# A change to a kernel

A Trainium2 kernel in raw Bass. Each change is traced through the code before it is run; then its result is given, and at the end why.

## The inputs

From the reference program:

~~~python
D_MODEL = 2048
BATCH = 1
SEQ = 512
DEPTH = 1
CHUNK = 64
D_MIX = D_MODEL
D_RWKV = D_MIX // 2
RWKV_HEAD = 64
RWKV_HEADS = D_RWKV // RWKV_HEAD
D_CONV = D_MIX - D_RWKV
CONV_WIDTH = 3
D_IN = 3 * D_RWKV + 3 * D_CONV
LORA_DECAY = 64
LORA_AAA = 64
LORA_GATE = 160
GN_EPS = 64e-5
RMS_EPS = 1e-6
PEER_HEADS = 8
PEER_NKEYS = 128
PEER_EXPERTS = PEER_NKEYS * PEER_NKEYS
PEER_QDIM = 512
PEER_HALF = PEER_QDIM // 2
PEER_TOPK = 16
PEER_BLOCK = 128
kernel_name = "hymba_rwkv7_shortconv_peer_block"
_drawn_inputs = setup_inputs
def setup_inputs(seed: int = 0) -> dict:
    key = jax.random.key(seed)
    ks = jax.random.split(key, 32)
    f32 = jnp.float32
    L, D = DEPTH, D_MODEL
    def nrm(k, shape, scale):
        return jax.random.normal(k, shape, f32) * scale
    x = jax.random.normal(ks[0], (BATCH, SEQ, D), f32)
    norm_mix = 1.0 + nrm(ks[1], (L, D), 0.02)
    w_in = nrm(ks[2], (L, D, D_IN), D ** -0.5)
    mu_rkv = jax.random.uniform(ks[3], (L, 3 * D_RWKV), f32)
    mu_lora = jax.random.uniform(ks[4], (L, 3, D), f32)
    w0 = -3.0 + nrm(ks[5], (L, D_RWKV), 1.0)
    w1 = nrm(ks[6], (L, D, LORA_DECAY), D ** -0.5)
    w2 = nrm(ks[7], (L, LORA_DECAY, D_RWKV), 0.5 * LORA_DECAY ** -0.5)
    a0 = nrm(ks[8], (L, D_RWKV), 0.5)
    a1 = nrm(ks[9], (L, D, LORA_AAA), D ** -0.5)
    a2 = nrm(ks[10], (L, LORA_AAA, D_RWKV), 0.5 * LORA_AAA ** -0.5)
    g1 = nrm(ks[11], (L, D, LORA_GATE), D ** -0.5)
    g2 = nrm(ks[12], (L, LORA_GATE, D_RWKV), LORA_GATE ** -0.5)
    k_k = 0.85 + nrm(ks[13], (L, D_RWKV), 0.05)
    k_a = 1.0 + nrm(ks[14], (L, D_RWKV), 0.05)
    r_k = nrm(ks[15], (L, RWKV_HEADS, RWKV_HEAD), 0.1)
    gn_w = 1.0 + nrm(ks[16], (L, D_RWKV), 0.02)
    gn_b = nrm(ks[17], (L, D_RWKV), 0.02)
    conv_w = nrm(ks[18], (L, CONV_WIDTH, D_CONV), CONV_WIDTH ** -0.5)
    w_out = nrm(ks[19], (L, D_MIX, D), D_MIX ** -0.5)
    norm_ffn = 1.0 + nrm(ks[20], (L, D), 0.02)
    peer_wq = nrm(ks[21], (L, D, PEER_HEADS * PEER_QDIM), D ** -0.5)
    peer_keys = nrm(ks[22], (L, PEER_HEADS, 2, PEER_NKEYS, PEER_HALF), PEER_HALF ** -0.5)
    peer_u = nrm(ks[23], (L, PEER_EXPERTS, D), D ** -0.5)
    peer_v = nrm(ks[24], (L, PEER_EXPERTS, D), 0.05)
    norm_final = 1.0 + nrm(ks[25], (D,), 0.02)
    return {"x": x, "norm_mix": norm_mix, "w_in": w_in, "mu_rkv": mu_rkv, "mu_lora": mu_lora,
            "w0": w0, "w1": w1, "w2": w2, "a0": a0, "a1": a1, "a2": a2, "g1": g1, "g2": g2,
            "k_k": k_k, "k_a": k_a, "r_k": r_k, "gn_w": gn_w, "gn_b": gn_b, "conv_w": conv_w,
            "w_out": w_out, "norm_ffn": norm_ffn, "peer_wq": peer_wq, "peer_keys": peer_keys,
            "peer_u": peer_u, "peer_v": peer_v, "norm_final": norm_final}
def setup_inputs(seed=0):
    import zlib
    import numpy as np
    out = dict(_drawn_inputs(seed))
    spreads = {}
    factors = {'w1': 6.065,
     'w2': 6.091,
     'k_k': 5.28,
     'k_a': 3.438,
     'gn_w': 8.0,
     'gn_b': 8.0,
     'norm_ffn': 8.0,
     'peer_wq': 2.991,
     'peer_keys': 3.007,
     'peer_u': 3.329,
     'peer_v': 2.988,
     'norm_final': 2.724}
    for name, (base, spread) in spreads.items():
        noise = np.random.default_rng([zlib.crc32(name.encode()), seed]).standard_normal(out[name].shape)
        drawn = base * np.exp(spread * noise) if base else spread * noise
        out[name] = __import__('jax').numpy.asarray(drawn.astype(out[name].dtype))
    for name, factor in factors.items():
        out[name] = (out[name] * factor).astype(out[name].dtype)
    return out
~~~

## The kernel

This version passes the check below. Parts that the changes do not touch are left out, as marked.

~~~python
from contextlib import ExitStack
import concourse.bass as bass
from concourse import mybir
F32 = mybir.dt.float32
I32 = mybir.dt.int32
U32 = mybir.dt.uint32
ALU = mybir.AluOpType
ACT = mybir.ActivationFunctionType
AX_X = mybir.AxisListType.X
P = 128
T, D = 512, 2048
SPAN = 256
SPANS = T // SPAN
BLOCKS = SPAN // P
KT = D // P
CHUNK = 64
CHUNKS = SPAN // CHUNK
HALF = 64
D_RWKV = D // 2
PAIRS = D_RWKV // P
CONVS = D_RWKV // P
LEVELS = 6
W_TILES = 6 * PAIRS
LORA_W, LORA_A, LORA_G = 64, 64, 160
LORA = LORA_W + LORA_A + LORA_G
HEADS, HALVES, NKEYS, TOPK = 8, 2, 128, 16
SIDES = HEADS * HALVES
Q_TILES = 2 * SIDES
PICKS = HEADS * TOPK
RMS_EPS, GN_EPS = 1e-6, 64e-5
EXP_M_HALF = 0.6065306597126334
FAR = -3.0e38
GELU_C, GELU_S = 0.044715, 0.7978845608028654
# ... lines 34 to 41 left out
for _name, _n in (("ident", P), ("head_ones", P), ("head_mean", P), ("eye", CHUNK), ("before", CHUNK),
                  ("upto", CHUNK), ("low0", CHUNK), ("up", LEVELS * CHUNK), ("keep", SPAN), ("iota16", TOPK)):
    CON[_name] = (sum(n for _, n in CON.values()), _n)
N_CON = sum(n for _, n in CON.values())
# ... lines 46 to 51 stand in the diff
    def __len__(self):
        return len(self.names)
    def after(self, n, name):
        return n * len(self.names) + self.names.index(name) + 1
# ... lines 56 to 60 left out
NORM1 = Steps("mean_sq", "inv", "scaled")
NORM2 = Steps("sum0", "sum1", "sum2", "sum3", "mean_sq", "inv", "scaled")
PICKED = Steps("shifted", "expert_parts", "row", "row_f", "row_hot", "row_part", "row_expert", "col", "col_f", "col_hot",
               "col_part", "col_expert", "expert", "gate_sum", "gate_inv", "gates")
GELU = Steps("square", "cube", "inner", "half", "coef")
FIN = Steps("mean_sq", "inv", "out")
def scan_order():
    order = []
    for pair in range(CHUNKS // 2):
# ... lines 70 to 75 left out
        for c in both:
            order += [(c, name, 0) for name in ("rhs", "SA", "Y", "dS")]
    return order
# ... lines 79 to 85 stand in the diff
            return ctx.enter_context(nc.sbuf_tensor(name, shape, dt))
        def sem(name):
            return ctx.enter_context(nc.semaphore(name))
# ... lines 89 to 91 left out
        yT = sb("yT", [P, KT, SPAN])
        ring = sb("ring", [P, RING, D])
        gath = sb("gath", [P, GATHERS, D])
        acc = sb("acc", [P, BLOCKS, D])
        h2 = sb("h2", [P, BLOCKS, D])
        S_COLS = 33 * CHUNK * PAIRS
        S = sb("S", [P, S_COLS])
# ... lines 99 to 103 left out
        state = sb("state", [P, 2, PAIRS * CHUNK])
        ssq = sb("ssq", [P, 8])
        rstd = sb("rstd", [P, 8])
        pick_i = sb("pick_i", [P, BLOCKS, PICKS], I32)
        gates = sb("gates", [P, BLOCKS, PICKS])
        dots = sb("dots", [P, BLOCKS, PICKS])
        gel = sb("gel", [P, 2, PICKS])
        p_end = sb("p_end", [P, PAIRS, CHUNKS])
        banks = [ctx.enter_context(nc.psum_tensor(f"bank{i}", [P, 512], F32)) for i in range(8)]
        def v(name, i, n=1):
            return vec[:, VEC[name][0] + i:VEC[name][0] + i + n]
        def c_(name, i=0, n=None):
            o, w = CON[name]
            return con[:, o + i:o + i + (w if n is None else n)]
# ... lines 118 to 123 left out
        R_c, A_c, B_c, K_c, bonus = chan
# ... lines 125 to 138 left out
        B_t, K_t, V_t, L_T, LK_T, X, X_T, W_b, M_b = ([bufs[9 * q + i] for q in range(2)] for i in range(9))
        rhs_b, SA_b, sum_b = bufs[18:21]
        y_c = [wide[0][:, 0:SPAN], wide[1][:, 0:SPAN]]
# ... lines 142 to 155 stand in the diff
            return S[:, t0 - n:t0]
        top_s = take(BLOCKS * SIDES * TOPK).rearrange("p (b s k) -> p b s k", b=BLOCKS, s=SIDES)
        top_i = take(BLOCKS * SIDES * TOPK).bitcast(U32).rearrange("p (b s k) -> p b s k", b=BLOCKS, s=SIDES)
        cand_s = take(BLOCKS * PICKS).rearrange("p (b n) -> p b n", b=BLOCKS)
        cand_i = take(BLOCKS * PICKS).bitcast(U32).rearrange("p (b n) -> p b n", b=BLOCKS)
# ... lines 161 to 167 stand in the diff
        p1 = p0 + 2 * PICKS * TOPK
        top_f = S[:, p1:p1 + SIDES * TOPK]
# ... lines 170 to 172 left out
        e_2 = S[:, p1 + 640:p1 + 640 + PICKS]
        g_e = S[:, p1 + 768:p1 + 768 + PICKS]
# ... lines 175 to 180 stand in the diff
        ring_ready = [sem(f"ring_ready{i}") for i in range(RING)]
        ring_used = sem("ring_used")
        norm_act, norm_dve = sem("norm_act"), sem("norm_dve")
        turned = sem("turned")
        turned_out = sem("turned_out")
        lora_split = sem("lora_split")
        lora_mm, lora_act = sem("lora_mm"), sem("lora_act")
        tile_out = sem("tile_out")
        z_mm, z_act = sem("z_mm"), sem("z_act")
        exp_act = sem("exp_act")
        mix = sem("mix")
# ... lines 192 to 198 stand in the diff
        res_loaded = sem("res_loaded")
        norm2_act, norm2_dve = sem("norm2_act"), sem("norm2_dve")
        turned2, turned2_out = sem("turned2"), sem("turned2_out")
        score_mm, score_out = sem("score_mm"), sem("score_out")
        pick = sem("pick")
        pick_act = sem("pick_act")
        gathered = [sem(f"gathered{i}") for i in range(GATHERS)]
        row_used = sem("row_used")
# ... lines 207 to 212 stand in the diff
        TK_SIDE = 5 * BLOCKS
        TK_HEAD = 6 * BLOCKS
# ... lines 215 to 228 left out
        def side_after(span, side):
            return span * PICK_SPAN + (side + 1) * TK_SIDE + (side // 2) * TK_HEAD
# ... lines 231 to 244 stand in the diff
        block = ctx.enter_context(nc.Block())
        @block.sync
        def _(sp):
# ... lines 248 to 258 stand in the diff
                sp.dma_start(lora_cur, A["lora_in"]).then_inc(lora_loaded, 16)
                for i in range(W_TILES):
                    m, slot, _ = ring_item(span, i)
                    if m >= RING:
                        sp.wait_ge(ring_used, m - RING + 1)
                    sp.dma_start(ring[:, slot, :], A["w_in"][i]).then_inc(ring_ready[slot], 16)
                m, slot, _ = ring_item(span, W_TILES)
                sp.wait_ge(ring_used, m - RING + 1)
                sp.dma_start(ring[:, slot, :], A["g2"]).then_inc(ring_ready[slot], 16)
                for k in range(KT):
                    m, slot, _ = ring_item(span, W_TILES + 1 + k)
                    sp.wait_ge(ring_used, m - RING + 1)
                    sp.dma_start(ring[:, slot, :], A["w_out"][k * P:(k + 1) * P, :]).then_inc(ring_ready[slot], 16)
# ... lines 272 to 291 stand in the diff
            def tile(span, i, item, rhs, n):
                _, slot, ready = ring_item(span, item)
                if i >= 4:
                    pe.wait_ge(*tile_taken(span, i - 4))
                pe.wait_ge(ring_ready[slot], ready)
# ... lines 297 to 300 left out
            def turn(src, sem_in, ready, done):
# ... lines 302 to 309 left out
            def pair_mm(bank, lhsT, rhs, terms=1):
                for h in range(PAIRS):
                    for q in range(2):
                        rows = slice(q * HALF, (q + 1) * HALF)
# ... lines 314 to 317 left out
            for span in range(SPANS):
# ... lines 319 to 362 left out
                for i, (c, name, l) in enumerate(ORDER):
                    q = c % 2
                    n = span * CHUNKS + c
                    ts = slice(c * CHUNK, (c + 1) * CHUNK)
# ... lines 367 to 369 left out
                    def cols(buf):
                        return lambda h, _=0: buf[:, h * CHUNK:(h + 1) * CHUNK]
                    def chn(buf):
                        return lambda h, _=0: buf[:, h, ts]
                    def eye(h, par):
# ... lines 375 to 387 left out
                    elif name == "RB_T":
                        mm = pair_mm(bank, [chn(B_c)], [chn(R_c)])
# ... lines 390 to 396 stand in the diff
                        pe.wait_ge(*scan_done(span, c, "W", l))
                        if l > 1:
                            pe.wait_ge(*scan_done(span, c, "X_T", l - 1))
                        mm = pair_mm(bank, [cols(X_T[q])], [cols(W_b[q])])
                    elif name == "X_T":
                        pe.wait_ge(*scan_done(span, c, "W", l))
# ... lines 403 to 470 left out
                pe.wait_ge(turned2_out, NB8 * (span + 1))
                pe.wait_ge(res_loaded, 16 * 4 * (span + 1))
# ... lines 473 to 475 left out
                        scores(i // 2 - 1)
# ... lines 477 to 482 stand in the diff
                    act.wait_ge(x_loaded, 16 * BLOCKS * (span + 1))
                    if span:
                        act.wait_ge(turned2_out, NB8 * span)
                    act.activation(yT[:, 8 * b:8 * b + 8, :], x_in[:, b, :].rearrange("p (k t) -> p k t", k=8),
                                   ACT.Square, accum_out=ssq[:, b:b + 1]).then_inc(norm_act, 1)
# ... lines 488 to 523 left out
                for i, (c, name, l) in enumerate(ORDER):
# ... lines 525 to 528 left out
                    src = banks[i % 8][:, :]
                    if name == "Y":
                        dst = yT[:, 0:PAIRS, c * CHUNK:(c + 1) * CHUNK]
                        src = src.rearrange("p (h t) -> p h t", h=PAIRS)
                    else:
                        dst = {"B_t": B_t[q], "K_t": K_t[q], "V_t": V_t[q], "W": W_b[q], "rhs": rhs_b, "SA": SA_b}[name]
# ... lines 535 to 540 stand in the diff
                    act.activation(y_sq[h % 2], y_c[h % 2], ACT.Square).then_inc(outn_act, 1)
                    act.wait_ge(var_mm, n + 1)
# ... lines 543 to 549 stand in the diff
                    b, k4 = divmod(n, 4)
                    act.wait_ge(turned2, span * NB8 + n + 1)
                    act.activation(hT_v[:, 4 * k4:4 * k4 + 4, PAD + b * P:PAD + (b + 1) * P],
                                   banks[n][:, :].rearrange("p (k t) -> p k t", k=4), ACT.Copy).then_inc(turned2_out, 1)
                def score_copy(s):
# ... lines 555 to 558 left out
                    act.activation(sc[s % 2], banks[4 + s % 2][:, 0:SPAN].rearrange("p (b n) -> p b n", b=BLOCKS),
                                   ACT.Copy).then_inc(score_out, 1)
                for i in range(Q_TILES):
                    act.wait_ge(ring_used, span * RING_PER_SPAN + W_TILES + 1 + KT + i + 1)
                    if i >= 4:
                        act.wait_ge(score_mm, span * SIDES + (i - 4) // 2 + 1)
                    act.activation(q_T[i % 4], banks[i % 4][:, 0:SPAN], ACT.Copy).then_inc(tile_out, 1)
# ... lines 566 to 586 stand in the diff
                n = [start]
                def step(ins):
                    n[0] += 1
                    ins.then_inc(signal, 1)
# ... lines 591 to 596 stand in the diff
            dve.wait_ge(zeroed, 2)
            for span in range(SPANS):
                step = chain(lora_split, 4 * span)
                dve.wait_ge(lora_loaded, 16 * (span + 1))
                for j, (c0, c1) in enumerate(((0, 64), (64, 128), (128, LORA))):
# ... lines 602 to 607 stand in the diff
                step = chain(norm_dve, span * BLOCKS * len(NORM1))
# ... lines 609 to 615 left out
                for n in range(NB8):
                    b, k4 = divmod(n, 4)
                    dve.wait_ge(turned, span * NB8 + n + 1)
                    gain = v("norm_mix", 4 * k4, 4).unsqueeze(2).to_broadcast([P, 4, P])
# ... lines 620 to 625 stand in the diff
                    if h == 0:
                        dve.wait_ge(lora_mm, 3 * (span + 1))
                    dve.wait_ge(z_act, 2 * n + 1)
# ... lines 629 to 634 stand in the diff
                        dve.wait_ge(*tile_taken(span, 3 * h + j))
# ... lines 636 to 651 stand in the diff
                    step(dve.tensor_tensor(kk, kk_raw, nrm, ALU.mult))
                    step(dve.tensor_tensor(kk_sq, kk, sig_a, ALU.mult))
                    step(dve.tensor_tensor(B_c[:, h, :], kk_sq, e_n, ALU.mult))
# ... lines 655 to 660 stand in the diff
                    n = span * CONVS + t
                    i = 3 * PAIRS + 3 * t
                    bx, bb = (i + 1) % 4, (i + 2) % 4
# ... lines 664 to 713 stand in the diff
                    dve.wait_ge(mean_mm, n + 1)
# ... lines 715 to 718 left out
                    step(dve.tensor_scalar(y_t[2], y_t[1], v("gn_w", h), v("gn_b", h), ALU.mult, ALU.add))
# ... lines 720 to 741 stand in the diff
                    dve.wait_ge(score_out, span * SIDES + s + 1)
                    src = sc[s % 2]
# ... lines 744 to 749 left out
                    for b in range(BLOCKS):
# ... lines 751 to 756 stand in the diff
                    for b in range(BLOCKS):
# ... lines 758 to 766 left out
                    for b in range(BLOCKS):
# ... lines 768 to 773 stand in the diff
                    top = cand_s[:, b, 0:PICKS:TOPK].unsqueeze(2).to_broadcast([P, HEADS, TOPK])
# ... lines 775 to 792 left out
                    dve.wait_ge(pick_act, span * BLOCKS + b + 1)
                    step(dve.tensor_reduce(g_s, kview(g_e), AX_X, ALU.add))
                    step(dve.reciprocal(g_r, g_s))
# ... lines 796 to 863 stand in the diff
                        if table == "peer_u":
                            pool.wait_ge(pick, picked(span, b, "expert"))
                        for k in range(PICKS):
                            slot = rows % GATHERS
# ... lines 868 to 888 left out
    lora = np.concatenate([np.asarray(inp[n], f)[0] for n in ("w1", "a1", "g1")], axis=1)
# ... lines 890 to 899 left out
    head = np.kron(np.eye(2), np.ones((HALF, HALF)))
# ... lines 901 to 925 left out
    A = {n: nc.dram_tensor("in_" + n, a.shape, F32, kind="ExternalInput").ap() for n, a in arrays.items()}
# ... lines 927 to 930 left out
~~~

## The check

Each version is built for the chip and then run in the instruction-level simulator with its race detector on. The run must end, and the outputs must be finite and agree with the reference within bounds. A version can fail by a data race, a semaphore race, a deadlock, NaN or inf, wrong values, a read of memory that it has not written, or a refusal by the build. The simulator fills memory that was never written with NaN and refuses most reads of bytes that still belong to an earlier tile. The race detector takes semaphore waits and drains, with what follows from them, as order. Queue order serves between TensorE's matmuls and transposes, except in the row-tile case below; on another engine it does not order a compute instruction's write after an earlier compute instruction's read, whatever the distance. It also counts as data races, when nothing orders them, two engines on one PSUM bank and 32-partition quadrant, reads included; two matmuls from different row tiles of one tiling mode into one bank and quadrant; and two Pool instructions in which different Q7 cores both read or both write the same 16 partitions, the cores being counted from each operand's start partition. A wait on an engine's compute instruction covers its earlier compute instructions. Most reads of SBUF or PSUM bytes last written under another tensor's name are refused, padding included.

## Change 1, to the kernel above

~~~diff
--- before.py
+++ after.py
@@ -46,6 +46,10 @@
 RING = 3
 RING_PER_SPAN = W_TILES + 1 + KT + Q_TILES
 GATHERS = 4
+ROWS_SPAN = BLOCKS * 2 * PICKS
+ROWS = {"lora": 8, "turn": 8, "head": 10, "conv": 9, "scan": 88, "outn": 4, "w_out": 40, "side": 11, "norm2": 8}
+assert ROWS["lora"] + ROWS["turn"] + PAIRS * ROWS["head"] + CONVS * ROWS["conv"] + ROWS["scan"] == ROWS_SPAN // 2
+assert PAIRS * ROWS["outn"] + ROWS["w_out"] + ROWS["norm2"] + SIDES * ROWS["side"] == ROWS_SPAN // 2
 class Steps:
     def __init__(self, *names):
         self.names = list(names)
@@ -79,7 +83,22 @@
 ORDER = scan_order()
 BY_ACT = ("B_t", "K_t", "V_t", "W", "rhs", "SA", "Y")
 ACT_STEPS = [s for s in ORDER if s[1] in BY_ACT]
-DVE_STEPS = [s for s in ORDER if s[1] not in BY_ACT]
+def dve_ops():
+    ops = []
+    for c, name, l in ORDER:
+        if name in BY_ACT:
+            if name == "W" and l < LEVELS - 1:
+                ops.append(("mask", c, "M", l + 1))
+            continue
+        ops.append(("take", c, name, l))
+        if name == "L_T":
+            ops += [("mask", c, "M", 0), ("eye", c, "X_T", 0), ("mask", c, "M", 1)]
+        elif name == "L":
+            ops.append(("eye", c, "L", 0))
+        elif name == "dS":
+            ops.append(("decay", c, "dS", 0))
+    return ops
+DVE_OPS = dve_ops()
 def hymba(nc, A):
     with ExitStack() as ctx:
         def sb(name, shape, dt=F32):
@@ -142,14 +161,14 @@
         y_sq = [wide[2][:, 0:SPAN], wide[3][:, 0:SPAN]]
         y_sd = [wide[4][:, 0:SPAN], wide[5][:, 0:SPAN]]
         y_t = [wide[6 + i][:, 0:SPAN] for i in range(4)]
-        x_res = S[:, 0:BLOCKS * D].rearrange("p (b d) -> p b d", b=BLOCKS)
+        x_mid = S[:, 0:BLOCKS * D].rearrange("p (b d) -> p b d", b=BLOCKS)
         gain_f = S[:, BLOCKS * D:(BLOCKS + 1) * D]
         keys = S[:, (BLOCKS + 1) * D:(BLOCKS + 3) * D].rearrange("p (s k n) -> p s k n", s=SIDES, k=2)
         q0 = (BLOCKS + 3) * D
         q_T = [S[:, q0 + i * SPAN:q0 + (i + 1) * SPAN] for i in range(4)]
         sc = [S[:, q0 + 4 * SPAN + i * SPAN:q0 + 4 * SPAN + (i + 1) * SPAN].rearrange("p (b n) -> p b n", b=BLOCKS)
               for i in range(2)]
-        t0 = 0
+        t0 = q0 + 6 * SPAN
         def take(n):
             nonlocal t0
             t0 += n
@@ -161,7 +180,7 @@
         rest = take(BLOCKS * NKEYS).rearrange("p (b n) -> p b n", b=BLOCKS)
         cand = take(BLOCKS * TOPK * TOPK).rearrange("p (b n) -> p b n", b=BLOCKS)
         cand2 = take(BLOCKS * TOPK * TOPK).rearrange("p (b n) -> p b n", b=BLOCKS)
-        assert t0 <= BLOCKS * D
+        assert t0 <= S_COLS
         p0 = BLOCKS * D
         hot = S[:, p0:p0 + PICKS * TOPK]
         hot_v = S[:, p0 + PICKS * TOPK:p0 + 2 * PICKS * TOPK]
@@ -175,6 +194,8 @@
         g_s = S[:, p1 + 896:p1 + 896 + HEADS]
         g_r = S[:, p1 + 912:p1 + 912 + HEADS]
         assert p1 + 920 <= q0
+        fin_junk = yT[:, 0:KT // 2, :]
+        gain_last = yT[:, KT // 2:KT, :].rearrange("p k t -> p (k t)")
         consts_in = sem("consts_in")
         x_loaded = sem("x_loaded")
         lora_loaded = sem("lora_loaded")
@@ -192,7 +213,7 @@
         sums_mm, sqrt_act = sem("sums_mm"), sem("sqrt_act")
         conv = sem("conv")
         pad_set, pad_saved = sem("pad_set"), sem("pad_saved")
-        scan_mm, scan_act, scan_dve, scan_pool = sem("scan_mm"), sem("scan_act"), sem("scan_dve"), sem("scan_pool")
+        scan_mm, scan_act, scan_dve = sem("scan_mm"), sem("scan_act"), sem("scan_dve")
         mean_mm, var_mm, gate_mm = sem("mean_mm"), sem("var_mm"), sem("gate_mm")
         outn, outn_act = sem("outn"), sem("outn_act")
         wout_mm = sem("wout_mm")
@@ -207,6 +228,7 @@
         gelu, gelu_act = sem("gelu"), sem("gelu_act")
         fin_dve, fin_act = sem("fin_dve"), sem("fin_act")
         fin_gain = sem("fin_gain")
+        acc_set = sem("acc_set")
         stored = sem("stored")
         zeroed = sem("zeroed")
         NB8 = BLOCKS * 4
@@ -231,14 +253,7 @@
         def scan_done(span, c, name, l=0):
             if name in BY_ACT:
                 return scan_act, span * len(ACT_STEPS) + ACT_STEPS.index((c, name, l)) + 1
-            extra = sum(1 for s in DVE_STEPS[:DVE_STEPS.index((c, name, l)) + 1] if s[1] in ("L", "dS"))
-            total = len(DVE_STEPS) + sum(1 for s in DVE_STEPS if s[1] in ("L", "dS"))
-            return scan_dve, span * total + DVE_STEPS.index((c, name, l)) + 1 + extra
-        def pool_done(span, c, l):
-            pair, q = divmod(c, 2)
-            per_pair = 2 * (LEVELS + 1)
-            n = span * (CHUNKS // 2) * per_pair + pair * per_pair
-            return n + (2 * (q + 1) if l == 0 else 4 + 2 * (l - 1) + q + 1)
+            return scan_dve, span * len(DVE_OPS) + max(i for i, o in enumerate(DVE_OPS) if o[1:] == (c, name, l)) + 1
         def ring_item(span, i):
             m = span * RING_PER_SPAN + i
             return m, m % RING, 16 * (m // RING + 1)
@@ -248,11 +263,18 @@
             sp.dma_start(con[:, :], A["consts"]).then_inc(consts_in, 16)
             sp.dma_start(vec[:, :], A["vecs"]).then_inc(consts_in, 16)
             sp.dma_start(w2a2[:, :], A["w2a2"]).then_inc(consts_in, 16)
+            def gain_and_store(span, front):
+                sp.wait_ge(ring_used, front * RING_PER_SPAN + W_TILES + 1 + KT)
+                sp.dma_start(gain_last, A["norm_final"].partition_broadcast(P)).then_inc(fin_gain, 16)
+                for b in range(BLOCKS):
+                    n = span * BLOCKS + b
+                    sp.wait_ge(fin_dve, FIN.after(n, "out"))
+                    sp.dma_start(A["out"][n * P:(n + 1) * P, :], acc[:, b, :]).then_inc(stored, 16)
             for span in range(SPANS):
                 rows = slice(span * SPAN, (span + 1) * SPAN)
                 if span:
                     sp.wait_ge(pick, span * PICK_SPAN)
-                    sp.wait_ge(pick_act, span * BLOCKS)
+                    sp.wait_ge(acc_set, span * BLOCKS)
                 xs = A["x"][rows, :].rearrange("(b p) d -> b p d", p=P)
                 for b in range(BLOCKS):
                     sp.dma_start(x_in[:, b, :], xs[b]).then_inc(x_loaded, 16)
@@ -272,20 +294,16 @@
                     if k == 0:
                         sp.wait_ge(outn, (span + 1) * PAIRS * len(OUTN))
                         for b in range(BLOCKS):
-                            sp.dma_start(x_res[:, b, :], xs[b]).then_inc(res_loaded, 16)
+                            sp.dma_start(x_mid[:, b, :], xs[b]).then_inc(res_loaded, 16)
                         sp.dma_start(gain_f, A["norm_ffn"].partition_broadcast(P)).then_inc(res_loaded, 16)
                         sp.dma_start(keys, A["keys"]).then_inc(res_loaded, 16)
                 for i in range(Q_TILES):
                     m, slot, _ = ring_item(span, W_TILES + 1 + KT + i)
                     sp.wait_ge(ring_used, m - RING + 1)
                     sp.dma_start(ring[:, slot, :], A["wq"][i]).then_inc(ring_ready[slot], 16)
-                sp.wait_ge(row_used, span * BLOCKS * 2 * PICKS + BLOCKS * PICKS)
-                sp.dma_start(h2[:, 1, :], A["norm_final"].partition_broadcast(P)).then_inc(fin_gain, 16)
-                for b in range(BLOCKS):
-                    n = span * BLOCKS + b
-                    sp.wait_ge(fin_dve, FIN.after(n, "out"))
-                    sp.dma_start(A["out"][n * P:(n + 1) * P, :], acc[:, b, :]).then_inc(stored, 16)
-            sp.wait_ge(stored, 16 * SPANS * BLOCKS)
+                if span:
+                    gain_and_store(span - 1, span)
+            gain_and_store(SPANS - 1, SPANS - 1)
         @block.tensor
         def _(pe):
             pe.wait_ge(consts_in, 48)
@@ -390,7 +408,7 @@
                     elif name == "RK_T":
                         mm = pair_mm(bank, [chn(K_c)], [chn(R_c)])
                     elif name == "W":
-                        pe.wait_ge(scan_pool, pool_done(span, c, l))
+                        pe.wait_ge(*scan_done(span, c, "M", l))
                         pe.wait_ge(*scan_done(span, c, "X" if l > 1 else "L", l - 1 if l > 1 else 0))
                         mm = pair_mm(bank, [cols(M_b[q])], [cols(X[q])])
                     elif name == "X":
@@ -477,6 +495,21 @@
                 scores(SIDES - 1)
         @block.scalar
         def _(act):
+            def gelu_tanhs(span):
+                for b in range(BLOCKS):
+                    n = span * BLOCKS + b
+                    act.wait_ge(gelu, GELU.after(n, "inner"))
+                    act.activation(gel[:, 0, :], gel[:, 0, :], ACT.Tanh, scale=GELU_S).then_inc(gelu_act, 1)
+            def final_roots(span):
+                for b in range(BLOCKS):
+                    n = span * BLOCKS + b
+                    act.wait_ge(row_used, span * ROWS_SPAN + (BLOCKS + b + 1) * PICKS)
+                    if b:
+                        act.wait_ge(fin_act, 2 * n)
+                    act.activation(fin_junk, acc[:, b, :].rearrange("p (k t) -> p k t", t=SPAN), ACT.Square,
+                                   accum_out=ssq[:, 4 + b:5 + b]).then_inc(fin_act, 1)
+                    act.wait_ge(fin_dve, FIN.after(n, "mean_sq"))
+                    act.activation(rstd[:, 4 + b:5 + b], ssq[:, 6 + b:7 + b], ACT.Sqrt).then_inc(fin_act, 1)
             act.wait_ge(consts_in, 48)
             for span in range(SPANS):
                 for b in range(BLOCKS):
@@ -535,6 +568,8 @@
                     if i < 4:
                         act.wait_ge(pad_saved, span + 1)
                     act.activation(dst, src, ACT.Copy).then_inc(scan_act, 1)
+                if span:
+                    gelu_tanhs(span - 1)
                 for h in range(PAIRS):
                     n = span * PAIRS + h
                     act.wait_ge(outn, OUTN.after(n, "center"))
@@ -543,7 +578,7 @@
                     act.activation(y_sd[h % 2], banks[2 + h % 2][:, 0:SPAN], ACT.Sqrt, bias=v("eps", 1)).then_inc(outn_act, 1)
                 for b in range(BLOCKS):
                     act.wait_ge(norm2_dve, NORM2.after(span * BLOCKS + b, "sum3"))
-                    act.activation(h2[:, b, :], acc[:, b, :], ACT.Square, accum_out=ssq[:, b:b + 1]).then_inc(norm2_act, 1)
+                    act.activation(h2[:, b, :], x_mid[:, b, :], ACT.Square, accum_out=ssq[:, b:b + 1]).then_inc(norm2_act, 1)
                     act.wait_ge(norm2_dve, NORM2.after(span * BLOCKS + b, "mean_sq"))
                     act.activation(rstd[:, b:b + 1], ssq[:, 2 + b:3 + b], ACT.Sqrt).then_inc(norm2_act, 1)
                 for n in range(NB8):
@@ -566,21 +601,18 @@
                     if i % 2 == 0 and i:
                         score_copy(i // 2 - 1)
                 score_copy(SIDES - 1)
+                if span:
+                    final_roots(span - 1)
                 for b in range(BLOCKS):
                     act.wait_ge(pick, picked(span, b, "shifted"))
                     act.activation(g_e, g_e, ACT.Exp).then_inc(pick_act, 1)
-                for b in range(BLOCKS):
-                    n = span * BLOCKS + b
-                    act.wait_ge(gelu, GELU.after(n, "inner"))
-                    act.activation(gel[:, 0, :], gel[:, 0, :], ACT.Tanh, scale=GELU_S).then_inc(gelu_act, 1)
-                for b in range(BLOCKS):
-                    n = span * BLOCKS + b
-                    act.wait_ge(row_used, span * BLOCKS * 2 * PICKS + (BLOCKS + b + 1) * PICKS)
-                    if b:
-                        act.wait_ge(fin_act, 2 * n)
-                    act.activation(h2[:, 0, :], acc[:, b, :], ACT.Square, accum_out=ssq[:, 4 + b:5 + b]).then_inc(fin_act, 1)
-                    act.wait_ge(fin_dve, FIN.after(n, "mean_sq"))
-                    act.activation(rstd[:, 4 + b:5 + b], ssq[:, 6 + b:7 + b], ACT.Sqrt).then_inc(fin_act, 1)
+                if span:
+                    act.wait_ge(stored, 16 * BLOCKS * span)
+                act.wait_ge(norm2_dve, NORM2.after(span * BLOCKS + BLOCKS - 1, "sum3"))
+                for b in range(BLOCKS):
+                    act.activation(acc[:, b, :], x_mid[:, b, :], ACT.Copy).then_inc(acc_set, 1)
+            gelu_tanhs(SPANS - 1)
+            final_roots(SPANS - 1)
         @block.vector
         def _(dve):
             def chain(signal, start):
@@ -591,6 +623,61 @@
                     dve.wait_ge(signal, n[0])
                 step.count = n
                 return step
+            def by_head(ap):
+                return ap.rearrange("p (h t) -> p h t", h=PAIRS)
+            def each_head(name):
+                return c_(name).unsqueeze(1).to_broadcast([P, PAIRS, CHUNK])
+            def row(r):
+                slot, n = r % GATHERS, r // GATHERS
+                span, r_span = divmod(r, ROWS_SPAN)
+                table, b, k = r_span // (BLOCKS * PICKS), r_span // PICKS % BLOCKS, r_span % PICKS
+                dve.wait_ge(gathered[slot], 16 * (n + 1))
+                if table == 0:
+                    ins = dve.tensor_tensor_reduce(gath[:, slot, :], gath[:, slot, :], h2[:, b, :], 1.0, 0.0,
+                                                   ALU.mult, ALU.add, dots[:, b, k:k + 1])
+                else:
+                    if r_span == BLOCKS * PICKS:
+                        dve.wait_ge(acc_set, BLOCKS * (span + 1))
+                    dve.wait_ge(row_used, r)
+                    ins = dve.scalar_tensor_tensor(out=acc[:, b, :], in0=gath[:, slot, :], scalar=gates[:, b, k:k + 1],
+                                                   in1=acc[:, b, :], op0=ALU.mult, op1=ALU.add)
+                ins.then_inc(row_used, 1)
+            next_row = 0
+            def rows(count):
+                nonlocal next_row
+                for _ in range(count):
+                    row(next_row)
+                    next_row += 1
+            def between(span, count):
+                if span:
+                    rows(count)
+            def rows_over(span, i, n, count):
+                if span:
+                    rows((i + 1) * count // n - i * count // n)
+            def gelus(span):
+                dve.wait_ge(row_used, span * ROWS_SPAN + BLOCKS * PICKS)
+                for b in range(BLOCKS):
+                    n = span * BLOCKS + b
+                    step = chain(gelu, n * len(GELU))
+                    x, g0, g1 = dots[:, b, :], gel[:, 0, :], gel[:, 1, :]
+                    step(dve.tensor_tensor(g0, x, x, ALU.mult))
+                    step(dve.tensor_tensor(g1, g0, x, ALU.mult))
+                    step(dve.scalar_tensor_tensor(out=g0, in0=g1, scalar=GELU_C, in1=x, op0=ALU.mult, op1=ALU.add))
+                    dve.wait_ge(gelu_act, n + 1)
+                    step(dve.scalar_tensor_tensor(out=g1, in0=g0, scalar=1.0, in1=x, op0=ALU.add, op1=ALU.mult))
+                    step(dve.scalar_tensor_tensor(out=gates[:, b, :], in0=g1, scalar=0.5, in1=gates[:, b, :],
+                                                  op0=ALU.mult, op1=ALU.mult))
+            def final(span):
+                for b in range(BLOCKS):
+                    n = span * BLOCKS + b
+                    step = chain(fin_dve, n * len(FIN))
+                    dve.wait_ge(fin_act, 2 * n + 1)
+                    step(dve.tensor_scalar(ssq[:, 6 + b:7 + b], ssq[:, 4 + b:5 + b], 1.0 / D, RMS_EPS, ALU.mult, ALU.add))
+                    dve.wait_ge(fin_act, 2 * n + 2)
+                    step(dve.reciprocal(rstd[:, 6 + b:7 + b], rstd[:, 4 + b:5 + b]))
+                    dve.wait_ge(fin_gain, 16 * (span + 1))
+                    step(dve.scalar_tensor_tensor(out=acc[:, b, :], in0=acc[:, b, :], scalar=rstd[:, 6 + b:7 + b],
+                                                  in1=gain_last, op0=ALU.mult, op1=ALU.mult))
             dve.wait_ge(consts_in, 48)
             dve.memset(state[:, 0, :], 0.0).then_inc(zeroed, 1)
             dve.memset(h_pad[:, :, :], 0.0).then_inc(zeroed, 1)
@@ -602,6 +689,7 @@
                     mu = v("mu_lora", j * KT, KT).unsqueeze(2).to_broadcast([P, KT, c1 - c0])
                     step(dve.tensor_tensor(lora_prev[:, :, c0:c1], lora_cur[:, :, c0:c1], mu, ALU.mult))
                 step(dve.tensor_tensor(lora_cur, lora_cur, lora_prev, ALU.subtract))
+                rows_over(span, 0, 1, ROWS["lora"])
                 if span:
                     dve.wait_ge(ring_used, span * RING_PER_SPAN)
                 dve.tensor_copy(hT_v[:, :, 0:PAD], h_pad[:, :, :]).then_inc(pad_set, 1)
@@ -620,6 +708,7 @@
                     dve.tensor_tensor(hT_v[:, 4 * k4:4 * k4 + 4, PAD + b * P:PAD + (b + 1) * P],
                                       banks[n][:, :].rearrange("p (k t) -> p k t", k=4), gain, ALU.mult)\
                        .then_inc(turned_out, 1)
+                    rows_over(span, n, NB8, ROWS["turn"])
                 step = chain(mix, span * PAIRS * len(MIX))
                 for h in range(PAIRS):
                     n = span * PAIRS + h
@@ -629,6 +718,7 @@
                     step(dve.tensor_scalar(lw, sig_w, -EXP_M_HALF, None, ALU.mult))
                     step(dve.tensor_tensor_scan(lp, c_("keep"), lw, 0.0, ALU.mult, ALU.add))
                     step(dve.tensor_tensor(lm, lp, lw, ALU.subtract))
+                    between(span, 1)
                     outs = (r_s, k_s, yT[:, h, :])
                     for j in range(3):
                         src = raw[h % 2][j]
@@ -636,16 +726,19 @@
                         step(dve.tensor_tensor(diff, src[:, PAD - 1:PAD - 1 + SPAN], src[:, PAD:PAD + SPAN], ALU.subtract))
                         step(dve.scalar_tensor_tensor(out=outs[j], in0=diff, scalar=v("mu_rkv", j * PAIRS + h),
                                                       in1=src[:, PAD:PAD + SPAN], op0=ALU.mult, op1=ALU.add))
+                        between(span, 2)
                     step(dve.tensor_scalar(kk_raw, k_s, v("k_k", h), None, ALU.mult))
                     step(dve.tensor_tensor(kk_sq, kk_raw, kk_raw, ALU.mult))
                     dve.wait_ge(z_act, 2 * n + 2)
                     step(dve.tensor_scalar(a_gain, sig_a, 1.0, v("k_a", h), ALU.subtract, ALU.mult))
                     step(dve.scalar_tensor_tensor(out=k_new, in0=a_gain, scalar=1.0, in1=k_s, op0=ALU.add, op1=ALU.mult))
                     step(dve.scalar_tensor_tensor(out=rk, in0=r_s, scalar=v("r_k", h), in1=k_new, op0=ALU.mult, op1=ALU.mult))
+                    between(span, 1)
                     dve.wait_ge(exp_act, 3 * n + 3)
                     step(dve.tensor_tensor(R_c[:, h, :], r_s, e_p, ALU.mult))
                     step(dve.tensor_tensor(K_c[:, h, :], k_new, e_n, ALU.mult))
                     step(dve.tensor_copy(p_end[:, h, :], e_p[:, CHUNK - 1:SPAN:CHUNK]))
+                    between(span, 1)
                     dve.wait_ge(sqrt_act, n + 1)
                     step(dve.tensor_scalar(nrm, nrm, 1e-12, None, ALU.max))
                     step(dve.reciprocal(nrm, nrm))
@@ -655,6 +748,7 @@
                     step(dve.scalar_tensor_tensor(out=A_c[:, h, :], in0=kk, scalar=-1.0, in1=e_m, op0=ALU.mult, op1=ALU.mult))
                     dve.wait_ge(sums_mm, n + 1)
                     step(dve.tensor_tensor(bonus[:, h, :], banks[6][:, 0:SPAN], yT[:, h, :], ALU.mult))
+                    between(span, ROWS["head"] - 9)
                 assert step.count[0] == (span + 1) * PAIRS * len(MIX)
                 step = chain(conv, span * CONVS * len(CONV))
                 for t in range(CONVS):
@@ -664,50 +758,55 @@
                     dve.wait_ge(*tile_taken(span, i))
                     dve.wait_ge(ring_used, span * RING_PER_SPAN + 3 * PAIRS + 3 * t + 2)
                     step(dve.tensor_tensor(u_c, banks[bx][:, 0:WID], c_raw, ALU.mult))
+                    between(span, 3)
                     step(dve.tensor_scalar(conv_o[0], u_c[:, 0:SPAN], v("conv_w", t), None, ALU.mult))
                     step(dve.scalar_tensor_tensor(out=conv_o[1], in0=u_c[:, 1:1 + SPAN], scalar=v("conv_w", CONVS + t),
                                                   in1=conv_o[0], op0=ALU.mult, op1=ALU.add))
                     step(dve.scalar_tensor_tensor(out=conv_o[2], in0=u_c[:, 2:2 + SPAN], scalar=v("conv_w", 2 * CONVS + t),
                                                   in1=conv_o[1], op0=ALU.mult, op1=ALU.add))
+                    between(span, 3)
                     dve.wait_ge(ring_used, span * RING_PER_SPAN + 3 * PAIRS + 3 * t + 3)
                     step(dve.tensor_tensor(yT[:, PAIRS + t, :], banks[bb][:, PAD:PAD + SPAN], conv_o[2], ALU.mult))
+                    between(span, ROWS["conv"] - 6)
                 dve.tensor_copy(h_pad[:, :, :], hT_v[:, :, SPAN:SPAN + PAD]).then_inc(pad_saved, 1)
                 dve.wait_ge(pad_saved, span + 1)
-                total = len(DVE_STEPS) + sum(1 for s in DVE_STEPS if s[1] in ("L", "dS"))
-                step = chain(scan_dve, span * total)
-                wide_mask = lambda name: c_(name).unsqueeze(1).to_broadcast([P, PAIRS, CHUNK])
-                r3 = lambda ap: ap.rearrange("p (h t) -> p h t", h=PAIRS)
-                for i, (c, name, l) in enumerate(ORDER):
-                    if name in BY_ACT:
-                        continue
+                step = chain(scan_dve, span * len(DVE_OPS))
+                for i, (what, c, name, l) in enumerate(DVE_OPS):
+                    rows_over(span, i, len(DVE_OPS), ROWS["scan"])
                     q, n = c % 2, span * CHUNKS + c
                     ts = slice(c * CHUNK, (c + 1) * CHUNK)
-                    dve.wait_ge(scan_mm, span * len(ORDER) + i + 1)
-                    src = banks[i % 8][:, :]
-                    if name == "L_T":
-                        if c >= 2:
-                            dve.wait_ge(scan_pool, pool_done(span, c - 2, LEVELS - 1))
-                        step(dve.tensor_tensor(r3(L_T[q]), r3(src), wide_mask("before"), ALU.mult))
+                    if what == "mask":
+                        if l > 1:
+                            dve.wait_ge(scan_mm, span * len(ORDER) + ORDER.index((c, "W", l - 1)) + 1)
+                        mask = c_("up", l * CHUNK, CHUNK).unsqueeze(1).to_broadcast([P, PAIRS, CHUNK])
+                        step(dve.tensor_tensor(by_head(M_b[q]), by_head(L_T[q]), mask, ALU.mult))
+                        continue
+                    if what == "eye":
+                        src, dst = (M_b[q], X_T[q]) if name == "X_T" else (X[q], X[q])
+                        step(dve.tensor_tensor(by_head(dst), by_head(src), each_head("eye"), ALU.add))
+                        continue
+                    if what == "decay":
+                        end = p_end[:, :, c:c + 1].to_broadcast([P, PAIRS, CHUNK])
+                        step(dve.tensor_tensor(by_head(state[:, (n + 1) % 2, :]), by_head(sum_b), end, ALU.mult))
+                        continue
+                    k = ORDER.index((c, name, l))
+                    dve.wait_ge(scan_mm, span * len(ORDER) + k + 1)
+                    src = banks[k % 8][:, :]
+                    if name in ("L_T", "LK_T"):
+                        step(dve.tensor_tensor(by_head((L_T if name == "L_T" else LK_T)[q]), by_head(src),
+                                               each_head("before"), ALU.mult))
                     elif name == "L":
-                        step(dve.tensor_tensor(r3(X[q]), r3(src), wide_mask("low0"), ALU.mult))
-                        step(dve.tensor_tensor(r3(X[q]), r3(X[q]), wide_mask("eye"), ALU.add))
-                    elif name == "LK_T":
-                        step(dve.tensor_tensor(r3(LK_T[q]), r3(src), wide_mask("before"), ALU.mult))
-                    elif name == "RB_T":
-                        step(dve.tensor_tensor(B_c[:, :, ts], r3(src), wide_mask("upto"), ALU.mult))
-                    elif name == "RK_T":
-                        step(dve.tensor_tensor(K_c[:, :, ts], r3(src), wide_mask("upto"), ALU.mult))
-                    elif name == "X":
-                        step(dve.tensor_tensor(X[q], src, X[q], ALU.add))
-                    elif name == "X_T":
-                        if l == 1:
-                            dve.wait_ge(scan_pool, pool_done(span, c, 0))
-                        step(dve.tensor_tensor(X_T[q], src, X_T[q], ALU.add))
+                        step(dve.tensor_tensor(by_head(X[q]), by_head(src), each_head("low0"), ALU.mult))
+                    elif name in ("RB_T", "RK_T"):
+                        step(dve.tensor_tensor((B_c if name == "RB_T" else K_c)[:, :, ts], by_head(src),
+                                               each_head("upto"), ALU.mult))
+                    elif name in ("X", "X_T"):
+                        dst = (X if name == "X" else X_T)[q]
+                        step(dve.tensor_tensor(dst, src, dst, ALU.add))
                     elif name == "dS":
-                        end = p_end[:, :, c:c + 1].to_broadcast([P, PAIRS, CHUNK])
                         step(dve.tensor_tensor(sum_b, src, state[:, n % 2, :], ALU.add))
-                        step(dve.tensor_tensor(r3(state[:, (n + 1) % 2, :]), r3(sum_b), end, ALU.mult))
-                assert step.count[0] == (span + 1) * total
+                if span:
+                    gelus(span - 1)
                 step = chain(outn, span * PAIRS * len(OUTN))
                 for h in range(PAIRS):
                     n = span * PAIRS + h
@@ -720,22 +819,23 @@
                     step(dve.tensor_tensor(y_t[3], y_t[2], bonus[:, h, :], ALU.add))
                     dve.wait_ge(gate_mm, n + 1)
                     step(dve.tensor_tensor(yT[:, h, :], y_t[3], banks[4 + h % 2][:, 0:SPAN], ALU.mult))
-                if span:
-                    dve.wait_ge(stored, 16 * BLOCKS * span)
+                    between(span, ROWS["outn"])
+                between(span, ROWS["w_out"])
                 step = chain(norm2_dve, span * BLOCKS * len(NORM2))
                 dve.wait_ge(res_loaded, 16 * 4 * (span + 1))
                 dve.wait_ge(ring_used, span * RING_PER_SPAN + W_TILES + 1 + KT)
                 for b in range(BLOCKS):
                     for n in range(4):
                         cs = slice(n * 512, (n + 1) * 512)
-                        step(dve.tensor_tensor(acc[:, b, cs], banks[4 * b + n][:, :], x_res[:, b, cs], ALU.add))
+                        step(dve.tensor_tensor(x_mid[:, b, cs], banks[4 * b + n][:, :], x_mid[:, b, cs], ALU.add))
                     n = span * 2 * BLOCKS + 2 * b
                     dve.wait_ge(norm2_act, n + 1)
                     step(dve.tensor_scalar(ssq[:, 2 + b:3 + b], ssq[:, b:b + 1], 1.0 / D, RMS_EPS, ALU.mult, ALU.add))
                     dve.wait_ge(norm2_act, n + 2)
                     step(dve.reciprocal(rstd[:, 2 + b:3 + b], rstd[:, b:b + 1]))
-                    step(dve.scalar_tensor_tensor(out=h2[:, b, :], in0=acc[:, b, :], scalar=rstd[:, 2 + b:3 + b],
+                    step(dve.scalar_tensor_tensor(out=h2[:, b, :], in0=x_mid[:, b, :], scalar=rstd[:, 2 + b:3 + b],
                                                   in1=gain_f, op0=ALU.mult, op1=ALU.mult))
+                    between(span, ROWS["norm2"] // BLOCKS)
                 step = chain(pick, span * PICK_SPAN)
                 eights = (slice(0, 8), slice(8, 16))
                 for s in range(SIDES):
@@ -751,6 +851,7 @@
                         step(dve.max_index(top_i[:, b, s, 0:8], top_s[:, b, s, 0:8], src[:, b, :]))
                     for b in range(BLOCKS):
                         step(dve.max_index(top_i[:, b, s, 8:16], top_s[:, b, s, 8:16], rest[:, b, :]))
+                    between(span, ROWS["side"])
                     if s % 2 == 0:
                         continue
                     hs = slice((s // 2) * TOPK, (s // 2) * TOPK + 8), slice((s // 2) * TOPK + 8, (s // 2 + 1) * TOPK)
@@ -768,6 +869,8 @@
                         step(dve.max_index(cand_i[:, b, hs[0]], cand_s[:, b, hs[0]], cand[:, b, :]))
                     for b in range(BLOCKS):
                         step(dve.max_index(cand_i[:, b, hs[1]], cand_s[:, b, hs[1]], cand2[:, b, :]))
+                if span:
+                    final(span - 1)
                 dve.wait_ge(score_mm, span * SIDES + SIDES)
                 kview = lambda ap: ap.rearrange("p (h k) -> p h k", h=HEADS)
                 for b in range(BLOCKS):
@@ -796,68 +899,13 @@
                     step(dve.tensor_tensor(kview(gates[:, b, :]), kview(g_e),
                                            g_r.unsqueeze(2).to_broadcast([P, HEADS, TOPK]), ALU.mult))
                 assert step.count[0] == (span + 1) * PICK_SPAN
-                rows = span * BLOCKS * 2 * PICKS
-                for b in range(BLOCKS):
-                    for k in range(PICKS):
-                        slot, n = rows % GATHERS, rows // GATHERS
-                        dve.wait_ge(gathered[slot], 16 * (n + 1))
-                        dve.tensor_tensor_reduce(gath[:, slot, :], gath[:, slot, :], h2[:, b, :], 1.0, 0.0,
-                                                 ALU.mult, ALU.add, dots[:, b, k:k + 1]).then_inc(row_used, 1)
-                        rows += 1
-                for b in range(BLOCKS):
-                    n = span * BLOCKS + b
-                    step = chain(gelu, n * len(GELU))
-                    if b == 0:
-                        dve.wait_ge(row_used, rows)
-                    x, g0, g1 = dots[:, b, :], gel[:, 0, :], gel[:, 1, :]
-                    step(dve.tensor_tensor(g0, x, x, ALU.mult))
-                    step(dve.tensor_tensor(g1, g0, x, ALU.mult))
-                    step(dve.scalar_tensor_tensor(out=g0, in0=g1, scalar=GELU_C, in1=x, op0=ALU.mult, op1=ALU.add))
-                    dve.wait_ge(gelu_act, n + 1)
-                    step(dve.scalar_tensor_tensor(out=g1, in0=g0, scalar=1.0, in1=x, op0=ALU.add, op1=ALU.mult))
-                    step(dve.scalar_tensor_tensor(out=gates[:, b, :], in0=g1, scalar=0.5, in1=gates[:, b, :],
-                                                  op0=ALU.mult, op1=ALU.mult))
-                for b in range(BLOCKS):
-                    n = span * BLOCKS + b
-                    for k in range(PICKS):
-                        slot, m = rows % GATHERS, rows // GATHERS
-                        dve.wait_ge(gathered[slot], 16 * (m + 1))
-                        dve.wait_ge(row_used, rows)
-                        dve.scalar_tensor_tensor(out=acc[:, b, :], in0=gath[:, slot, :], scalar=gates[:, b, k:k + 1],
-                                                 in1=acc[:, b, :], op0=ALU.mult, op1=ALU.add).then_inc(row_used, 1)
-                        rows += 1
-                    step = chain(fin_dve, n * len(FIN))
-                    dve.wait_ge(fin_act, 2 * n + 1)
-                    step(dve.tensor_scalar(ssq[:, 6 + b:7 + b], ssq[:, 4 + b:5 + b], 1.0 / D, RMS_EPS, ALU.mult, ALU.add))
-                    dve.wait_ge(fin_act, 2 * n + 2)
-                    step(dve.reciprocal(rstd[:, 6 + b:7 + b], rstd[:, 4 + b:5 + b]))
-                    dve.wait_ge(fin_gain, 16 * (span + 1))
-                    step(dve.scalar_tensor_tensor(out=acc[:, b, :], in0=acc[:, b, :], scalar=rstd[:, 6 + b:7 + b],
-                                                  in1=h2[:, 1, :], op0=ALU.mult, op1=ALU.mult))
+            rows(BLOCKS * PICKS)
+            gelus(SPANS - 1)
+            rows(BLOCKS * PICKS)
+            final(SPANS - 1)
         @block.gpsimd
         def _(pool):
-            pool.wait_ge(consts_in, 48)
-            n_pool = 0
             for span in range(SPANS):
-                r3 = lambda ap: ap.rearrange("p (h t) -> p h t", h=PAIRS)
-                for pair in range(CHUNKS // 2):
-                    for l in range(LEVELS):
-                        for q in range(2):
-                            c = 2 * pair + q
-                            mask = c_("up", l * CHUNK, CHUNK).unsqueeze(1).to_broadcast([P, PAIRS, CHUNK])
-                            if l == 0:
-                                pool.wait_ge(*scan_done(span, c, "L_T"))
-                            elif l > 1:
-                                pool.wait_ge(scan_mm, span * len(ORDER) + ORDER.index((c, "W", l - 1)) + 1)
-                            if n_pool:
-                                pool.wait_ge(scan_pool, n_pool)
-                            pool.tensor_tensor(r3(M_b[q]), r3(L_T[q]), mask, ALU.mult).then_inc(scan_pool, 1)
-                            n_pool += 1
-                            if l == 0:
-                                eye = c_("eye").unsqueeze(1).to_broadcast([P, PAIRS, CHUNK])
-                                pool.wait_ge(scan_pool, n_pool)
-                                pool.tensor_tensor(r3(X_T[q]), r3(M_b[q]), eye, ALU.add).then_inc(scan_pool, 1)
-                                n_pool += 1
                 rows = span * BLOCKS * 2 * PICKS
                 for table in ("peer_u", "peer_v"):
                     for b in range(BLOCKS):
~~~

### Trace

1. Hunks in order.
- `ROWS_SPAN` = 512, `ROWS` budget, two asserts.
- `DVE_OPS` adds mask, eye and decay ops, the masks and the `X_T` eye taken from Pool.
- `x_res` becomes `x_mid`; `t0` starts at `q0 + 6*SPAN`, bounded by `S_COLS`.
- `fin_junk` = `yT[:, 0:8, :]`, `gain_last` = `yT[:, 8:16, :]`.
- `scan_pool` and `pool_done` go; `acc_set` is new; `scan_done` indexes `DVE_OPS`.
- SP: `gain_and_store`; the x load waits on `acc_set` instead of `pick_act`; the final `stored` wait goes.
- PE: "W" waits on `scan_done(..., "M", l)`.
- ACT: `gelu_tanhs` and `final_roots` run one span late; norm2 squares `x_mid`; copy `x_mid` to `acc`.
- DVE: `row`, `gelus`, `final` interleaved into span 1; scan rewritten; residual sum lands in `x_mid`; `stored` wait removed.
- Pool: mask work and `consts_in` wait removed.

2. Asserts and space. 8+8+80+72+88 = 256 and 32+40+8+176 = 256, both `ROWS_SPAN // 2`. `q0` = 10240, so `t0` starts at 11776; the takes add 512+512+256+256+256+512+512 = 2816, ending at 14592 against `S_COLS` = 16896. No SBUF tensor is added. Semaphores: one out, one in.

3. Row schedule in span 1, serving span 0. Head: 1 + 3×2 + 1 + 1 + 1 = 10 per h. Conv: 3+3+3 = 9. Rows 0..255 (table 0) end in the scan loop, then `gelus(0)` waits `row_used` ≥ 256. Rows 256..511: 32 outn, 40 w_out, 8 norm2, 176 side; `between(span, ROWS["side"])` stands before the `continue`, so all 16 sides count. After the loop `next_row` = 512, and rows 512..1023 follow around `gelus(1)`. Pool's order u, v, u, v matches `r // GATHERS`.

4. Do span 0's rows lose their operands to span 1? `h2` is read by rows ≤255. ACT rewrites it after `norm2_dve` "sum3", DVE at "scaled"; both come after DVE's wait `row_used` ≥ 256 in `gelus(0)`. `gates` is rewritten in span 1's pick steps, after `final(0)` waited `fin_act`, which waited `row_used` ≥ 512. `dots` is rewritten from row 512, after the chained gelu steps completed. `pick_i` is rewritten at "expert", after DVE waited every gather through row 511. Each overwrite has its wait.

5. `acc`. ACT copies after "sum3" of the last block, and for span 1 after `stored` ≥ 32, the full count of two stores. Row 256 waits `acc_set` ≥ 2, row 768 waits ≥ 4. SP reloads x, and later `x_mid`, only after `acc_set` ≥ 2. `final_roots(0)` waits `row_used` 384 and 512; the store waits `FIN.after(n, "out")`, closing the store's read.

6. `ssq`/`rstd`: columns 0..3 serve norm1 and norm2, 4..7 the final norm, disjoint. Reuse of column 4 by `final_roots(1)` follows row 895, behind `final(0)`'s chain.

7. Scan on DVE. A mask at level l+1 is queued right after ("W", l) in `ORDER` and waits `scan_mm` for that W matmul when l+1 > 1. Levels 0 and 1 follow `L_T`, chained: mask 0, eye into `X_T`, mask 1. PE's "W" at l needs (c, "M", l), which among PE's items depends only on earlier ones, so no cycle. `max` picks the eye op for "L" and decay for "dS", as `extra` did. Overwriting `M_b[q]` for chunk c+2 follows the `L_T` take's `scan_mm` wait, which covers the earlier W matmuls. The levels in `scan_order` are left out.

8. Deadlock at the end of span 1? ACT: `score_copy(15)`, then `final_roots(0)`. `score_copy(15)` can need at most side 13 of `pick`, which DVE reaches using gathers and ACT's earlier score copies; row 511 runs in side 15 after `score_out` 32. SP issues all `wq` loads before `gain_and_store(0, 1)`, so `fin_gain` arrives. `final(0)` completes, the stores fire, ACT's Exp gets "shifted", `stored` ≥ 32 is met. `gelu_tanhs(0)` sits after ACT's scan copies and `gelus(0)` after DVE's scan: no cycle.

9. `gain_last`, first call: SP waits `ring_used` ≥ 97+48+1+16 = 162, the last `w_out` tile of span 1, which covers PE's reads of `yT`. DVE's conv writes precede those reads. `fin_junk` is written after ACT waited `ring_used` for the q tiles, beyond 162. `final(0)` waits `fin_gain` ≥ 16 before reading.

10. Second call, `gain_and_store(1, 1)`: the same `ring_used` ≥ 162 is already met, and the DMA rewrites `gain_last`. Is it ordered after `final(0)`'s reads? SP previously waited `fin_dve` ≥ `FIN.after(1, "out")` = 6 for the second store, and that step is the last reader. For `fin_gain`: DVE's wait ≥ 16 precedes "out" n = 0, so the second increment comes after it; `final(1)` waits ≥ 32.

11. `fin_junk` is written four times, n = 0..3, by `ACT.Square`. n = 1 waits `fin_act` ≥ 2, n = 3 waits ≥ 6. n = 2 has b = 0 and skips that wait. It waits `row_used` ≥ 896; row 895 stands on DVE after `final(0)`, which waited `fin_act` ≥ 4, so the n = 1 write is complete. Reading `acc` as [P, 8, 256] matches `fin_junk`'s shape, the form norm1 already uses.

12. Removed waits. Pool's `consts_in` wait: its gathers first wait `picked(span, b, "expert")`, which follows DVE's own `consts_in` wait. DVE's `stored` wait moved to ACT with the write of `acc`. SP's `pick_act` wait is implied, since `acc_set` increments on ACT after both Exps. `sp.wait_ge(stored, 16 * SPANS * BLOCKS)` has no replacement: the last two stores are never awaited by any engine. No later instruction touches `acc` or `out`, so no pair of accesses is left unordered; the Trainium skill does not say how an unawaited final store is treated at the end of a run.

13. Relocated top-k buffers, columns 11776..14591. They no longer alias `x_mid`, which must live until the `acc` copy. Scan buffers in `S` are finished before norm2, and span 1's x load waits `pick` ≥ `PICK_SPAN`. The layouts of `x_in`, `wide` and `bufs` are left out. In-place `x_mid` sums read PSUM once and SBUF once, legal on DVE, after `res_loaded` ≥ 128 in span 1.

14. Weighing. Counts agree, each buffer shared across spans has an ordering wait, and no wait cycle appears. The riskiest new access is the second DMA into `gain_last`, closed by `sp.wait_ge(fin_dve, FIN.after(n, "out"))` of the previous call. The open points are the dropped final `stored` wait and the unprinted `S` layout. The version is expected to pass.

Verdict before the run: it passes the check (chance of passing: 62 in 100).

### Result

The version failed with a semaphore race.

~~~text
SemaphoreRace: The program ends on core 0 but no engine of the core is ordered after these semaphore increments. Wait for each on core 0 before the program ends (a plain Pool drain also waits for Pool's own DMAs):
  semaphore $153 stored: SP (I-467) (incremented it to 48), SP (I-469) (incremented it to 64)
~~~

## Trying a fix

Step 12 found it, though it and step 14 let it pass: increments of `stored` to 48 and 64, SP's I-467 and I-469, have no wait once `sp.wait_ge(stored, 16 * SPANS * BLOCKS)` is deleted. A repair must await 64 after the last call; SP issues both stores.

~~~diff
--- before.py
+++ after.py
@@ -305,4 +305,5 @@
                     gain_and_store(span - 1, span)
             gain_and_store(SPANS - 1, SPANS - 1)
+            sp.wait_ge(stored, 16 * SPANS * BLOCKS)
         @block.tensor
         def _(pe):
~~~

Two spans of two stores raise `stored` by 16 each, so the total is 64, and SP now ends only after that count. ACT's earlier wait for 32 is unaffected. The stores it waits for are already issued, and no other engine's section waits on SP behind its last line, so no cycle can form. The remaining risk is a fault hidden by the first, most likely in the unprinted layout of `S` under the relocated buffers; the printed waits make that unlikely. Chance of passing: 89 in 100.

The patched version passed the check.

The pass confirms that a wait for 64 closes the fault and that no second fault stood behind it in this run; the patched version was not run on a chip. The wait cures the fault and takes back one deletion only, with the interleaving kept. "A repair must await 64 after the last call" fixes the count, but any engine of the core could hold that wait at the end of its program.

## Why change 1 failed

The deciding rule comes from the message: every DMA's increment needs some engine of the core ordered after it before the program ends. Before the change, SP's deleted last line was that order for all four stores. By the Trainium skill, "DMA: Bandwidth & Descriptors", only the full increment means that a DMA's data has landed, so the patched version ends after the last rows of `out` are written.

The trace in hindsight. Step 12 tested only memory: "no pair of accesses is left unordered". The semaphore itself was not tested, although the check lists a semaphore race apart from a data race. The printed code gave the count: the one surviving wait, quoted in step 5, stops at 32 of 64, whatever the schedule. Step 14 listed the dropped wait as an open point, yet ranked the second DMA into `gain_last` as riskier and forecast a pass.

The sums in steps 2, 3 and 9 to 11 recount correctly. Step 8's "at most side 13" rests on `score_copy` lines that are left out.

To carry over. When a change moves DMAs or drops a wait in raw Bass, total the increments of each semaphore concerned and compare with the highest wait that remains. DMA increments above it are reported as a semaphore race at program end, even when no later instruction touches the data, unless something else orders an engine after them, as a plain Pool drain does for Pool's own DMAs.
